# A change to a kernel

A Trainium2 kernel in Tile. Each change is traced through the code before it is run; then its result is given, and at the end why.

## The inputs

From the reference program:

~~~python
D_MODEL = 1024
BATCH = 1
SEQ = 512
DEPTH = 2
N_A_LAYERS = DEPTH // 2
N_B_LAYERS = DEPTH - N_A_LAYERS
CHUNK = 128
GMLP_WIDTH = 2 * D_MODEL
GMLP_GROUPS = 16
GMLP_GROUP_DIM = GMLP_WIDTH // GMLP_GROUPS
N_HEADS = 16
HEAD_DIM = D_MODEL // N_HEADS
Q_BLOCK = 128
FFN_HIDDEN = -(-8 * D_MODEL // (3 * 256)) * 256
EPS = 1e-6
DEPTH_2 = 1
D_PLE = 256
M_HEADS = 4
M_QK = 128
M_V = 256
M_WIDTH = M_HEADS * M_V
M_CHUNK = 64
CONV_W = 4
A_HEADS = 8
A_DH = 64
A_WIDTH = A_HEADS * A_DH
IDX_HEADS = 8
IDX_DH = 64
TOPK_MAX = 256
REL_BUCKETS = 32
REL_MAX_DIST = 128
D_MIX = M_WIDTH + A_WIDTH
PROJ_SIZES = [
    M_HEADS * M_QK,
    M_HEADS * M_QK,
    M_WIDTH,
    M_WIDTH,
    M_WIDTH,
    2 * M_HEADS,
    A_WIDTH,
    A_WIDTH,
    A_WIDTH,
    A_WIDTH,
    IDX_HEADS * IDX_DH,
    IDX_DH,
    IDX_HEADS,
]
PROJ_TOTAL = int(sum(PROJ_SIZES))
SPLIT_POINTS = [int(v) for v in np.cumsum(PROJ_SIZES)[:-1]]
_drawn_inputs = setup_inputs
def setup_inputs(seed=0):
    out = dict(first_inputs(seed))
    for name, value in second_inputs(seed + 1).items():
        if name != "x":
            out[name + "_2"] = value
    return out
def setup_inputs(seed=0):
    import zlib
    import numpy as np
    out = dict(_drawn_inputs(seed))
    spreads = {}
    factors = {'pre_mix_g': 2.991,
     'post_ffn_g': 2.735,
     'a_b_in': 8.0,
     'a_ln_g': 8.0,
     'a_ln_b': 48.082,
     'kv_ada_b': 7.92,
     'kv_norm_g': 3.852,
     'k_norm_g': 8.0,
     'b_q_norm_g': 6.575,
     'rel_bias_2': 3.218,
     'm_norm_2': 3.551}
    for name, (base, spread) in spreads.items():
        noise = np.random.default_rng([zlib.crc32(name.encode()), seed]).standard_normal(out[name].shape)
        drawn = base * np.exp(spread * noise) if base else spread * noise
        out[name] = __import__('jax').numpy.asarray(drawn.astype(out[name].dtype))
    for name, factor in factors.items():
        out[name] = (out[name] * factor).astype(out[name].dtype)
    return out
~~~

## The kernel

This version passes the check below. Parts that the changes do not touch are left out, as marked.

~~~python
from contextlib import ExitStack
import math
import numpy as np
import concourse.bass as bass
from concourse import mybir
F32 = mybir.dt.float32
F32R = mybir.dt.float32r
BF16 = mybir.dt.bfloat16
AF = mybir.ActivationFunctionType
ALU = mybir.AluOpType
AX = mybir.AxisListType
P = 128
# ... lines 13 to 15 left out
KD = 8
GW = 2048
FH = 2816
KF = 22
EPS = 1e-6
RAW = 4
# ... lines 22 to 26 left out
NKB = 8
# ... lines 28 to 31 left out
GU = (0, 3)
DT = (4, 4)
# ... lines 34 to 55 left out
def _vecs(parts):
    out, at = [], 0
# ... lines 58 to 62 left out
def _bucket(dist):
    me = 16
# ... lines 65 to 78 left out
        for at, v in pairs:
# ... lines 80 to 151 left out
def body(tc, nc, a):
    V, S_, G, PE = nc.vector, nc.scalar, nc.gpsimd, nc.tensor
    with ExitStack() as es:
        pc = es.enter_context(tc.tile_pool(name="c", bufs=1))
        pw = es.enter_context(tc.tile_pool(name="w", bufs=4))
        ph = es.enter_context(tc.tile_pool(name="h", bufs=16))
        pt_ = es.enter_context(tc.tile_pool(name="t", bufs=TB))
        psm = es.enter_context(tc.tile_pool(name="sm", bufs=8))
        ps = es.enter_context(tc.tile_pool(name="ps", bufs=4, space=bass.MemoryType.PSUM))
        dr = es.enter_context(tc.tile_pool(name="dr", bufs=1, space=bass.MemoryType.DRAM))
# ... lines 162 to 167 left out
        def tile_of(pool, tag, dt=F32, n=512, bufs=None, p=P):
            kw = {} if bufs is None else {"bufs": bufs}
            return pool.tile([p, n], dt, tag=tag, name=nm(tag), **kw)[:]
        def T(dt=F32):
            return tile_of(pt_, "t", dt)
        def H(dt=F32R):
            return tile_of(ph, "h", dt)
        def small():
            return tile_of(psm, "sm", n=32)
        def junk():
            return tile_of(pc, "junk", BF16)
        def acc():
            return tile_of(ps, "acc")
        def tp():
            return tile_of(ps, "tp")
# ... lines 183 to 187 left out
        def row(src):
            t = tile_of(prow[0], "row", bufs=nrow[0])
            nc.sync.dma_start(t, src.broadcast_to((P, 512)))
            return t
        def scratch(shape, dt=F32):
            return dr.tile(shape, dt, name=nm("scr"))
# ... lines 194 to 201 left out
        modc = pc.tile([P, 112], F32, name="modc")
        gcol = pc.tile([P, 8 * 12], F32, name="gcol")
        kgain = pc.tile([P, 1], F32, name="kgain")
        cact = []
# ... lines 206 to 208 left out
        def load_w(src, n=1024):
            raw = tile_of(pw, "raw", n=1024, bufs=RAW)
            nc.sync.dma_start(raw[:, 0:n], src)
            return raw
        def wsplit(src, n=1024, share=0, alloc=None, raw=None):
            if raw is None:
                raw = load_w(src, n)
            hi, lo = [alloc(F32R) if alloc else tile_of(pw, q, F32R, 1024) for q in ("whi", "wlo")]
            S_.activation(hi[:, 0:n], raw[:, 0:n], AF.Copy)
            lo_n[0] += 1
            e = G if share and lo_n[0] % share == 0 else V
            e.tensor_sub(lo[:, 0:n], raw[:, 0:n], hi[:, 0:n].bitcast(F32))
            return hi, lo
        ADA = []
        for l in range(2):
            for v in ((2, 4, 3, 5) if l == 0 else (1, 0, 2, 4, 3, 5)):
                ADA += [(l * 48 + v * 8 + j) for j in range(8)]
            if l == 0:
# ... lines 227 to 248 stand in the diff
                    if len(done) % 8 == 0:
                        V.tensor_add(modc[:, col - 7:col + 1], modc[:, col - 7:col + 1], vc("adab", col - 7, 8))
                ada_next[0] += 1
        def need(c0):
            while c0 + 7 not in done:
                fill()
            return modc[:, c0:c0 + 8]
        gnext = [0]
        def newg():
            g = gcol[:, gnext[0] * 8:gnext[0] * 8 + 8]
            gnext[0] += 1
            return g
        def gain(csc, gname):
            sc = need(csc)
            g = newg()
            V.scalar_tensor_tensor(g, sc, 1.0, vc(gname, 0, 8), ALU.add, ALU.mult)
            return g
        def gb_row(cg, gname):
            gm = need(cg)
            g = newg()
            V.tensor_mul(g, gm, vc(gname, 0, 8))
            pt = tp()
            PE.transpose(pt[0:8, 0:P], g, ident[:])
            r = T()[0:8, 0:P]
            S_.activation(r, pt[0:8, 0:P], AF.Copy)
            scr = scratch([8, P])
            nc.sync.dma_start(scr[:], r)
            t = tile_of(pc, "gb", n=D)
            nc.sync.dma_start(t, scr[:].rearrange("j p -> (j p)").unsqueeze(0).broadcast_to((P, D)))
            return t
        def rsq(out, ss, scale):
            S_.activation(out, ss, AF.Sqrt, bias=epsc[0:out.partition_size(), :], scale=scale)
            V.reciprocal(out, out)
        def norm_rows(xr, out):
            ss = small()
            for h in range(2):
                S_.activation(junk(), xr[h], AF.Square, accum_out=ss[:, h:h + 1])
# ... lines 286 to 289 left out
        def to_T(ts, xn, g, sh, hi, lo, js=range(KD), spill=None):
# ... lines 291 to 293 left out
            for q, j in enumerate(js):
# ... lines 295 to 297 left out
                src = pt[:, (q % per) * n:(q % per + 1) * n]
                for i, t in enumerate(ts):
                    PE.transpose(src[:, i * P:(i + 1) * P], xn[t][j // 4][:, (j % 4) * P:(j % 4 + 1) * P], ident[:])
                if g is None:
                    S_.activation(hi[j][:, c], src, AF.Copy)
                    V.tensor_sub(lo[j][:, c], src, hi[j][:, c].bitcast(F32))
                    continue
                if spill is not None and q % per == per - 1:
                    raw, f = T(), T()
                    part = [(j - per + 1 + i, slice(i * n, (i + 1) * n)) for i in range(per)]
                    for i, s in part:
                        S_.activation(f[:, s], pt[:, s], AF.Identity, scale=g[:, i:i + 1], bias=sh[:, i:i + 1])
                    V.tensor_copy(raw, pt)
                    nc.gpsimd.dma_start(spill[j - per + 1:j + 1, :, c].rearrange("j p n -> p j n"), b3(raw, per))
                    for i, s in part:
                        V.tensor_copy(hi[i][:, c], f[:, s])
                        V.tensor_sub(lo[i][:, c], f[:, s], hi[i][:, c].bitcast(F32))
                if spill is not None:
                    continue
                if f is None:
                    f = T()
                fj = f[:, (q % per) * n:(q % per + 1) * n]
                if sh is None:
                    S_.activation(fj, src, AF.Copy, scale=g[:, j:j + 1])
                else:
                    S_.activation(fj, src, AF.Identity, scale=g[:, j:j + 1], bias=sh[:, j:j + 1])
                V.tensor_copy(hi[j][:, c], fj)
                V.tensor_sub(lo[j][:, c], fj, hi[j][:, c].bitcast(F32))
        def hpair():
            return [H() for _ in range(KD)], [H() for _ in range(KD)]
# ... lines 328 to 331 left out
        def gemm_a(h, w, n, evac, m=P, group=0, nfill=0, share=0):
            hi, lo = h
            i = 0
            while i < n:
                run = list(range(i, min(n, i + (group if i == 0 and group else 1))))
                ws, accs = [], []
                if len(run) == 1:
                    ws.append(wsplit(w[i], KD * m, share))
                    accs.append(tp() if group and i == group else acc())
                    fill(nfill if i >= 10 or not group else 0)
                    for k in range(KD):
                        mm3(accs[0][0:m], ws[0][0][:, k * m:(k + 1) * m], ws[0][1][:, k * m:(k + 1) * m],
                            hi[k], lo[k], k == 0, k == KD - 1)
                else:
                    raws = []
                    for q in run:
                        accs.append(acc())
                        raws.append(load_w(w[q], KD * m))
                        ws.append([tile_of(pw, q_, F32R, 1024) for q_ in ("whi", "wlo")])
                        S_.activation(ws[-1][0], raws[-1], AF.Copy)
                    for nh, c in enumerate((slice(0, 256), slice(256, 512))):
                        for k in range(KD):
                            for (wh, _), pt in zip(ws, accs):
                                PE.matmul(pt[:, c], wh[:, k * P:(k + 1) * P], hi[k][:, c], start=nh == k == 0, stop=False)
                                PE.matmul(pt[:, c], wh[:, k * P:(k + 1) * P], lo[k][:, c], start=False, stop=False)
                        for (wh, wl), pt, raw in zip(ws, accs, raws):
                            if nh == 0:
                                V.tensor_sub(wl, raw, wh.bitcast(F32))
                            for k in range(KD):
                                PE.matmul(pt[:, c], wl[:, k * P:(k + 1) * P], hi[k][:, c], start=False,
                                          stop=nh == 1 and k == KD - 1)
# ... lines 363 to 369 stand in the diff
            for gi in groups:
                tm = nch if head and gi == groups[0] else tail if gi == groups[-1] else 0
                accs = [acc() for _ in range(NT)]
                def part(t, c, wh, wl):
                    for kk in range(2):
                        k = 2 * c + kk
                        mm3(accs[t], hi[k][:, t * P:(t + 1) * P], lo[k][:, t * P:(t + 1) * P],
# ... lines 377 to 390 stand in the diff
                for t in range(NT):
                    for c, wh, wl in ws:
                        part(t, c, wh, wl)
                    evac(gi, t, accs[t])
        def chunks_a(h, w, n, evac):
            hi, lo = h
            def chunk(q):
                st = []
                def step(ws, k):
                    if k == 0:
                        st.append(acc())
                    c = slice(k * P, (k + 1) * P)
                    mm3(st[0], ws[0][:, c], ws[1][:, c], hi[k], lo[k], k == 0, k == KD - 1)
                    if k == KD - 1:
                        evac(q, st[0])
                return w[q], KD, step
            return [chunk(q) for q in range(n)]
        def chunks_b(h, w, g, kt, evac):
            hi, lo = h
            accs = []
            def chunk(c):
                def step(ws, n):
                    t, kk = n // 2, n % 2
                    k = 2 * c + kk
                    if k == 0:
                        accs.append(acc())
                    r = slice(t * P, (t + 1) * P)
                    o = slice(kk * 512, (kk + 1) * 512)
                    mm3(accs[t], hi[k][:, r], lo[k][:, r], ws[0][:, o], ws[1][:, o], k == 0, k == kt - 1)
                    if k == kt - 1:
                        evac(g, t, accs[t])
                return w[g, c], 2 * NT, step
            return [chunk(c) for c in range(kt // 2)]
        def between(chunks, share=1):
            todo = [(i, ch[2], n) for i, ch in enumerate(chunks) for n in range(ch[1])]
            ws = {}
            owed = [0.0]
            def go(n=None):
                owed[0] = len(todo) if n is None else owed[0] + n
                while owed[0] >= 1 and todo:
                    owed[0] -= 1
                    i, step, k = todo.pop(0)
                    for j in (i, i + 1):
                        if j < len(chunks) and j not in ws:
                            ws[j] = wsplit(chunks[j][0], share=share)
                    step(ws[i], k)
            return go
        def split(f, alloc=None, scale=1.0, out=None):
            h, l = out or [(alloc or H)(F32R) for _ in range(2)]
            S_.activation(h, f, AF.Copy, scale=scale)
            if scale == 1.0:
                V.tensor_sub(l, f, h.bitcast(F32))
            else:
                V.scalar_tensor_tensor(l, f, scale, h.bitcast(F32), ALU.mult, ALU.subtract)
            return h, l
        def post(gb, xsrc, xdst, alloc, done):
            ss = small()
            yg = {}
            def evac(g, t, pt):
                yg[t, g] = T()
                S_.activation(junk(), pt, AF.Square, accum_out=ss[:, 2 * t + g:2 * t + g + 1])
                V.tensor_mul(yg[t, g], pt, gb[:, g * 512:(g + 1) * 512])
                if g == 1:
                    rows = slice(t * P, (t + 1) * P)
                    xr = [alloc(), alloc()]
                    for h in range(2):
                        nc.sync.dma_start(xr[h], xsrc[rows, h * 512:(h + 1) * 512])
                    r = ss[:, 8 + t:9 + t]
                    V.tensor_add(r, ss[:, 2 * t:2 * t + 1], ss[:, 2 * t + 1:2 * t + 2])
                    rsq(r, r, 1.0 / D)
                    for h in range(2):
                        V.scalar_tensor_tensor(xr[h], yg[t, h], r, xr[h], ALU.mult, ALU.add)
                        nc.gpsimd.dma_start(xdst[rows, h * 512:(h + 1) * 512], xr[h])
                    xn = [yg[t, 0], yg[t, 1]]
                    norm_rows(xr, xn)
                    done(t, xn)
            return evac
        def halves(h, mod, spill=None):
            xn, gs = {}, []
            def done(t, n):
                if not gs:
                    gs.extend(mod())
                xn[t] = n
                if t % 2:
                    to_T((t - 1, t), xn, *gs, *h, spill=spill)
            return done
        def ffn(l, h, xsrc, xdst, gb, nxt):
            with tc.tile_pool(name=f"f{l}", bufs=44) as pf:
                def F(dt=F32):
                    return tile_of(pf, "s", dt)
                hh, hl = [], []
                pend = {}
                def evac(i, pt):
                    if i % 2 == 0:
                        pend[0] = T()
                        S_.activation(pend[0], pt, AF.Silu)
                    else:
                        s = pend[0]
                        V.tensor_mul(s, s, pt)
# ... lines 490 to 498 stand in the diff
        plscr = scratch([NT, 2, P, 512])
        accs = [acc() for _ in range(NT)]
        h = hpair()
        with tc.tile_pool(name="l0", bufs=20) as p0:
            prow[0] = p0
            def L(dt=F32):
                return tile_of(p0, "s", dt)
            def L2(dt=F32):
                return tile_of(p0, "d", dt, D, bufs=11)
            EVA = (0, 0)
# ... lines 509 to 514 left out
            for k in range(2):
                wpl.append(load_w(a["w_pl"][k, 0]))
# ... lines 517 to 528 left out
            bscr = scratch([8, 640])
            ada0, raws = {}, {}
            for k in range(PRE):
                ada0[k] = [ada_load(col, L2()) for col in (8 + k, k)]
                if k < 4:
                    raws[k] = load_w(a["w_v"][0, k // 2] if k % 2 == 0 else a["w_u"][k // 2])
# ... lines 535 to 537 left out
            ss = small()
            def embed(t, g):
# ... lines 540 to 543 left out
                ple[t, g] = T()
# ... lines 545 to 548 left out
            def norm2(t):
# ... lines 550 to 552 left out
                for i in range(4):
# ... lines 554 to 557 left out
                    else:
                        S_.activation(c, c, AF.Copy, scale=ri)
            def squares(t):
                for q in range(2):
                    S_.activation(junk(), xn[t][q], AF.Square, accum_out=ss[:, 2 * t + q:2 * t + q + 1])
# ... lines 563 to 572 left out
                cact.append(tile_of(pca, "cact", n=D))
# ... lines 574 to 655 left out
            def ev_u0(i, pt, alloc):
                us[i] = alloc()
                S_.activation(us[i], pt, AF.Gelu_apprx_tanh, bias=vc("bu", i))
# ... lines 659 to 662 left out
            gemm_b(h, a["w_v"], range(1, 4), KD, ev_v, nfill=2, raws=early_w)
            mv = small()
            for t in range(NT):
                V.bn_aggr(mv[:, 2 * t:2 * t + 2], stats[:, t, :, :])
            S_.activation(mv[:, 8:12], mv[:, 1:8:2], AF.Sqrt, bias=epsc[:], scale=1.0)
            V.reciprocal(mv[:, 8:12], mv[:, 8:12])
            def layer_norm(g):
                gr, br = row(a["lng"][g]), row(a["lnb"][g])
                for t in range(NT):
                    v = vt[t, g]
                    V.scalar_tensor_tensor(v, v, mv[:, 2 * t:2 * t + 1], gr, ALU.subtract, ALU.mult)
                    V.scalar_tensor_tensor(v, v, mv[:, 8 + t:9 + t], br, ALU.mult, ALU.add)
            tril = p0.tile([P, P], F32, tag="tril", name="tril", bufs=1)
# ... lines 676 to 678 left out
            def ready(g):
                rows[g] = L()
                nc.sync.dma_start(rows[g], a["wsT"][g])
                V.tensor_mul(b3(rows[g], 4), b3(rows[g], 4), tril[:].unsqueeze(1).broadcast_to((P, 4, P)))
                layer_norm(g)
            def ev_u(i, pt):
# ... lines 685 to 690 left out
                if i not in us:
                    ev_u0(i, pt, T)
# ... lines 693 to 697 left out
                y = T()
                V.tensor_add(b3(y, NT), b3(sp, NT), rows["bs"][:, o].unsqueeze(1).broadcast_to((P, NT, P)))
# ... lines 700 to 703 left out
                yh.append(both[0])
                yl.append(both[1])
            def ev_u1(i, pt):
                for j in range(NU) if i == LATE else ():
                    ev_u(j, None)
                if i < LATE:
                    ev_u0(i + NU, pt, T)
                    late.append(i + NU)
# ... lines 712 to 714 left out
                    late.clear()
                    ev_u(i + NU, pt)
            late = []
            gemm_a(h, a["w_u"][NU:], 16 - NU, ev_u1, share=0)
            gb = gb_row(16, "qmg0")
            hf = hpair()
            gemm_b((yh, yl), a["w_ao"], range(2), 16,
                   post(gb, xs[0], xs[1], L, halves(hf, lambda: (gain(32, "pfg0"), need(24)))), tail=4,
                   nfill=1.5)
        xkeep = {}
# ... lines 725 to 732 stand in the diff
        def headnorm(out, alloc):
            st = {}
            def evac(g, t, pt):
                if t == 0:
                    st[g] = (tile_of(pc, "hn", n=64, bufs=2), {}, tile_of(pc, "gb", n=D))
                ss, raw, sq = st[g]
                sq = sq[:, (t % 2) * 512:(t % 2 + 1) * 512]
                S_.activation(sq, pt, AF.Square)
                raw[t] = alloc(g, t)
                V.reduce_sum(ss[:, t * 8:t * 8 + 8], b3(sq, 8), AX.X)
                S_.activation(raw[t], pt, AF.Copy)
                if t == NT - 1:
                    rsq(ss[:, 32:64], ss[:, 0:32], 1.0 / 64)
                    for q in range(NT):
                        r = ss[:, 32 + q * 8:40 + q * 8]
                        V.tensor_mul(b3(raw[q], 8), b3(raw[q], 8), r.unsqueeze(2).broadcast_to((P, 8, 64)))
                        out[q, g] = raw[q]
            return evac
        def vsplit(g, t, pt, alloc, done):
            for q in range(2):
                o = alloc(g * 2 + q, t)
                ov = o.rearrange("p (a b d) -> p a b d", a=2, b=4)
                src = pt[:, q * 256:(q + 1) * 256].rearrange("p (a b d) -> p a b d", a=2, b=2)
                S_.activation(ov[:, :, 0:4:3, :], src, AF.Copy)
                V.tensor_sub(ov[:, :, 1, :], src[:, :, 0, :], ov[:, :, 0, :].bitcast(F32))
                V.tensor_sub(ov[:, :, 2, :], src[:, :, 1, :], ov[:, :, 3, :].bitcast(F32))
                done(g * 2 + q, t, o)
        def logsig(out, xin, n, tmpa):
            V.scalar_tensor_tensor(tmpa, xin, -1.0, xin, ALU.mult, ALU.max)
            S_.activation(tmpa, tmpa, AF.Exp, scale=-1.0)
            S_.activation(tmpa, tmpa, AF.Ln, bias=onec[0:n, :], scale=1.0)
# ... lines 764 to 767 left out
        VL = 3
        FL1 = (10, 0, 2, 3, 2)
        FL2 = (1, 4, 3, 2, 1)
        FL3 = (0, 4, 1, 3, 4)
        def pt_tiles(pool, bufs=1):
            return [pool.tile([P, 1280], F32R, tag=f"pt{q}", name=nm("pt"), bufs=bufs)[:] for q in range(2)]
        TOP, BOT = slice(0, 64), slice(64, 128)
        def stack(src, alloc):
            s0, s1 = alloc(F32R), alloc(F32R)
            for a_, me, ot in ((s0, TOP, BOT), (s1, BOT, TOP)):
# ... lines 778 to 797 stand in the diff
            for t in range(NT):
                PE.transpose(pt[:, t * P:(t + 1) * P], d[t, pr // 4][:, c:c + P], ident[:])
            return pt
        def ptiles(palloc, hd):
            p1, p2, p3 = (palloc(hd) for _ in range(3))
            return [p2[:, 384:512], p1[:, 0:256], p2[:, 0:384], p3]
        def attention(heads, prep, vd, md, palloc, ptalloc, out, go, FILL, done=None):
            qk = {}
            def scores(hd):
                pr, hv = hd // 2, hd % 2
                qs_, kh, kl = qk[pr][hv]
                st, st01 = small(), None
                bias, ptile = ahead.pop(hd)
                ptile = ptile or ptiles(palloc, hd)
                for i in SO:
# ... lines 813 to 824 left out
                    for q, (c0, c1, m) in enumerate(bias(i, p)):
# ... lines 826 to 828 left out
                    S_.activation(p, p, AF.Exp, scale=-1.0, bias=last, accum_out=st[:, 8 + i:9 + i])
                return ptile, st
            def normalise(ptile, st):
                for i in range(NT):
                    V.reciprocal(st[:, 12 + i:13 + i], st[:, 8 + i:9 + i])
                    if i in NA:
                        S_.activation(ptile[i], ptile[i], AF.Copy, scale=st[:, 12 + i:13 + i])
# ... lines 836 to 851 left out
            def values(hd, pts, o):
                hv, hq = hd % 2, hd % 4
                me = slice(64 * hv, 64 * hv + 64)
                ot = slice(64 - 64 * hv, 128 - 64 * hv)
                po = tp()
                for q, pt in enumerate(pts):
# ... lines 858 to 861 left out
                tmp = T()
                S_.activation(tmp[me], po[ot], AF.Copy)
                V.tensor_add(o[me], po[me], tmp[me])
            heads = list(heads)
# ... lines 866 to 872 left out
            for n, hd in enumerate(heads):
# ... lines 874 to 884 left out
                    normalise(*pend)
                go(FILL[3])
                if hd % 2 == 0:
                    o = out(hd // 2)
                values(hd, pts, o)
                if hd % 2 and done:
                    done(hd // 2)
                go(FILL[4])
            go()
        with tc.tile_pool(name="x", bufs=1) as px:
# ... lines 895 to 901 stand in the diff
                for pr in range(4 * g, 4 * g + 4):
                    pt = pair_t(kt_, pr)
# ... lines 904 to 911 stand in the diff
                if q < 2:
                    vt_[t, q] = o
                else:
                    nc.gpsimd.dma_start(vscr[(q - 2) * NT + t], o.bitcast(F32))
            gemm_b(hk, a["w_k"], range(2), KD, headnorm(kt_, ka), head=True, hshare=KH, then={1: lambda: kdone(0)})
            dcol = []
            dscr = scratch([16, 512])
            def forget():
                raw = load_w(a["w_f"], KD * 16)[:, 0:KD * 16]
                w3 = tile_of(pw, "whi", F32R, 1024)[:, 0:KD * 48]
                wv, rv = (q.rearrange("p (k n) -> p k n", k=KD) for q in (w3, raw))
# ... lines 923 to 926 left out
                for k in range(KD):
                    for q in range(2):
                        PE.matmul(pt[0:48], w3[:, k * 48:(k + 1) * 48], hk[q][k], start=k == q == 0,
                                  stop=k == KD - 1 and q == 1)
                f, f2, f3, dd, on = (tile_of(px, "q", bufs=8) for _ in range(5))
                G.memset(on[0:16], 1.0)
                S_.activation(f2[0:16], pt[32:48], AF.Copy)
                V.scalar_tensor_tensor(f[0:16], pt[0:16], vc("fb", 0)[0:16, :], f2[0:16], ALU.add, ALU.add)
                logsig(f2[0:16], f[0:16], 16, f3[0:16])
                V.tensor_tensor_scan(dd[0:16], on[0:16], f2[0:16], 0.0, ALU.mult, ALU.add)
                V.tensor_scalar_mul(f[0:16], dd[0:16], -1.0)
                nc.sync.dma_start(dscr[:], f[0:16])
            forget()
# ... lines 940 to 958 stand in the diff
            os_ = {}
            oh, ol = {}, {}
            def oa(pr):
                os_[pr] = H(F32)
                return os_[pr]
            def md_fox(hd):
                dr_ = row(dscr[hd:hd + 1, :])
                dg = T()
                G.tensor_add(b3(dg, NT), b3(dr_, NT), cmask[:].unsqueeze(1).broadcast_to((P, NT, P)))
                def bias(i, p):
                    r = [(0, i * P, dr_[:, 0:i * P])] if i else []
                    return r + [(i * P, (i + 1) * P, dg[:, i * P:(i + 1) * P])]
                return bias, None
            gates = {}
            def gated(pr):
                gates[pr, "n"] = gates.get((pr, "n"), 0) + 1
                if gates[pr, "n"] == 2:
                    s = gates[pr]
                    V.scalar_tensor_tensor(s, s, 1.0, os_[pr], ALU.add, ALU.mult)
                    oh[pr], ol[pr] = split(s, H, 0.5)
            def pair_done(pr):
                gated(pr)
                if pr in (VL, VL + 2):
                    q = 2 + (pr - VL) // 2
                    for t in range(NT):
                        vt_[t, q] = tile_of(px, "v", F32R, bufs=8)
                        nc.sync.dma_start(vt_[t, q].bitcast(F32), vscr[(q - 2) * NT + t])
            def ev_g(pr, pt):
                s = T() if pr > 3 else H(F32)
                S_.activation(s, pt, AF.Tanh, scale=0.5)
                gates[pr] = s
                gated(pr)
            def qk(dt):
                return tile_of(px, "qk", dt, bufs=NQB)
            def pa(hd):
                return H(F32) if hd % 2 else T()
            def fprep(pr):
                q, k = stack(pair_t(qt_, pr), qk), kload(pr)
                return (q[0], *k[0:2]), (q[1], *k[2:4])
            attention(range(8), fprep, vt_, md_fox, pa, lambda: pt_tiles(px), oa,
                      between(chunks_b(hx, a["w_q"], 1, KD, headnorm(qt_, qa)) + chunks_a(hx, a["w_g"], NG, ev_g)), FL1, pair_done)
            gb = gb_row(64, "qmg1")
            gf, sf = gain(80, "pfg1"), need(72)
            hf = []
            def fox_done(t, n):
                if t == 1:
                    hf.extend(hpair())
# ... lines 1006 to 1008 left out
            ev_wo = post(gb, xs[2], xs[3], lambda: tile_of(px, "hm", F32, bufs=16), fox_done)
            attention(range(8, 16), fprep, vt_, md_fox, lambda hd: qa(0, 0) if hd % 2 else T(),
                      lambda: pt_tiles(px), oa,
                      between(chunks_a(hx, a["w_g"][NG:], 8 - NG, lambda i, pt: ev_g(i + NG, pt))
                              + chunks_b((oh, ol), a["w_o"], 0, KD, ev_wo)), FL2, pair_done)
            gemm_b((oh, ol), a["w_o"], range(1, 2), KD, ev_wo, tail=4, share=OS)
        h = []
        def nxt1():
            h.extend(hpair())
            return halves(h, lambda: (vc("nin", 0, 8), None))
        ffn(1, hf, xs[3], xs[4], lambda: gb_row(88, "qfg1"), nxt1)
        with tc.tile_pool(name="z", bufs=NZ) as pz:
            prow[0] = pz
            nrow[0] = 3
            def Z(dt=F32):
                return tile_of(pz, "s", dt, n=516)[:, 0:512]
            def qk2(dt):
                return tile_of(pz, "qk", dt, bufs=NQK)
            bscr2 = scratch([8, P * 640])
            for hd in range(8):
                nc.sync.dma_start(bscr2[hd].rearrange("(p m) -> p m", p=P), bscr[hd:hd + 1, :].broadcast_to((P, 640)))
            iq, ik, gt = [], [], []
            def ev_ix(i, pt):
                if i < 4:
                    iq.append(stack(pt, Z))
                else:
# ... lines 1035 to 1037 left out
                    ik.append(split(k_, Z))
                    gt.append(T())
                    V.tensor_scalar_add(gt[0][64:128], pt[64:128], vc("bgate", 0)[64:128, :])
            gemm_a(h, a["w_ix"], 5, ev_ix, group=4)
            g = gt[0]
            iwt = T()
            S_.activation(iwt[0:12], g[96:108], AF.Copy, scale=8.0 ** -0.5)
# ... lines 1045 to 1050 left out
            lf, lt, la, lm, on = T(), T(), T(), T(), T()
# ... lines 1052 to 1054 left out
            V.tensor_tensor_scan(lt[0:4], on[0:4], lf[0:4], 0.0, ALU.mult, ALU.add)
            S_.activation(la[0:4], g[64:68], AF.Copy)
            V.tensor_sub(la[0:4], la[0:4], lt[0:4])
            V.tensor_tensor_scan(lm[0:4], on[0:4], la[0:4], 0.0, ALU.mult, ALU.max)
            V.tensor_add(lt[0:4], lt[0:4], lm[0:4])
            V.tensor_scalar_mul(lm[0:4], lm[0:4], -1.0)
            mscr = scratch([4, 512])
            nc.sync.dma_start(mscr[:], lm[0:4])
            am = pc.tile([P, 2, NT, 4], F32, name="am")
            def gates_T():
                pt = tp()
                for q, src in enumerate((la, lt)):
                    for t in range(NT):
                        o_ = (q * NT + t) * 4
                        PE.transpose(pt[:, o_:o_ + 4], src[0:4, t * P:(t + 1) * P], ident[0:4, 0:4])
                V.tensor_copy(am[:], pt[:, 0:32].rearrange("p (q t h) -> p q t h", q=2, t=NT))
                S_.activation(am[:, 1, :, :], am[:, 1, :, :], AF.Exp, scale=-1.0)
# ... lines 1072 to 1090 stand in the diff
            gemm_a(h, a["w_aqk"], 2, ev_a, share=2)
            masks = {}
            ikh, ikl = ik[0]
            for i in range(1, NT):
                n = (i + 1) * P
                qs = slice(i * P, (i + 1) * P)
                sc = Z()[:, 0:n]
                for hd in range(8):
                    qs_ = iq[hd // 2][hd % 2]
                    sp = tp()
                    PE.matmul(sp[:, 0:n], qs_[:, qs], ikh[:, 0:n], start=True, stop=False)
                    PE.matmul(sp[:, 0:n], qs_[:, qs], ikl[:, 0:n], start=False, stop=True)
                    r = T()[:, 0:n]
                    S_.activation(r, sp[:, 0:n], AF.Relu, scale=0.125)
# ... lines 1105 to 1107 left out
                    else:
                        V.scalar_tensor_tensor(sc, r, w, sc, ALU.mult, ALU.add)
                V.tensor_add(sc[:, n - P:n], sc[:, n - P:n], cmask[:])
                masks[i] = sc
            gemm_a(h, a["w_aqk"][2:8], 6, lambda i, pt: ev_a(i + 2, pt), share=0)
            gemm_b(h, a["w_av"], range(1), KD, lambda g, t, pt: vsplit(0, t, pt, lambda q, t: Z(F32R), aset), share=2)
            az = []
            def silu2(pt):
                s = T()
                S_.activation(s, pt, AF.Tanh, scale=0.5)
                V.scalar_tensor_tensor(s, s, 1.0, pt, ALU.add, ALU.mult)
                return s
            def ev_az(i, pt):
                s = Z()
                S_.activation(s, pt, AF.Tanh, scale=0.5)
                V.scalar_tensor_tensor(s, s, 1.0, pt, ALU.add, ALU.mult)
                az.append(s)
            gemm_a(h, a["w_az"], 4, ev_az, share=1)
            for i in range(1, NT):
                sc = masks[i]
                st = small()
# ... lines 1129 to 1131 left out
                V.tensor_scalar(sc, sc, -2e38, NEG, ALU.is_gt, ALU.mult)
            os_ = {}
            def md_dsa(hd):
                t = tile_of(prow[0], "row", bufs=3)
                b = bscr2[hd:hd + 1, :]
                nc.sync.dma_start(t, bass.AP(b.tensor, b.offset + 127, [[639, P], [1, 512]]))
                ptile = ptiles(lambda hd: Z() if hd % 2 else T(), hd)
                for i, p in enumerate(ptile):
# ... lines 1140 to 1145 left out
            hscr = scratch([4, P, 512])
            gscr = scratch([NT, 2, P, 512])
            gg = {}
            mnr = {}
            def ev_o(g, t, pt):
                if t == 0:
                    mnr[0] = row(a["mnorm"][g])
                s = Z()
                S_.activation(s, pt, AF.Tanh, scale=0.5)
                V.scalar_tensor_tensor(s, s, 1.0, mnr[0], ALU.add, ALU.mult)
                gg[t, g] = s
            def ev_z(g, t, pt):
# ... lines 1158 to 1164 stand in the diff
            attention(range(8), aprep, av, md_dsa, None, lambda: pt_tiles(pz, 2), oa2,
                      between(chunks_b(h, a["w_mo"], 0, KD, ev_o) + chunks_b(h, a["w_mz"], 0, KD, ev_z)), FL3)
            for pr in range(4):
                o = os_[pr]
                V.scalar_tensor_tensor(o, o, 0.5, az[pr], ALU.mult, ALU.mult)
                nc.sync.dma_start(hscr[pr], o)
            def moz(g):
                gemm_b(h, a["w_mo"], [g], KD, ev_o, share=1)
                gemm_b(h, a["w_mz"], [g], KD, ev_z, share=3)
            mqk = []
            def ev_qk(i, pt):
                c = T()
                j, isk = i // 2, i % 2
                w = [vc("conv", tap * 8 + isk * 4 + j) for tap in range(4)]
                S_.activation(c, pt, AF.Copy, scale=w[3])
                for tap in range(3):
                    s = 3 - tap
                    V.scalar_tensor_tensor(c[:, s:512], pt[:, 0:512 - s], w[tap], c[:, s:512], ALU.mult, ALU.add)
                s = silu2(c)
                mqk.append(split(s, Z, 0.5 * 128 ** -0.5 if isk else 0.5))
            gemm_a(h, a["w_mqk"], 8, ev_qk, share=MQ)
# ... lines 1186 to 1188 left out
            def ev_mv(g, t, pt):
                for q in range(2):
                    o = tile_of(pz, "s", F32R, n=516)
# ... lines 1192 to 1194 left out
                    G.tensor_copy(o[:, 256:258], onec[:].broadcast_to((P, 2)))
                    mvt[t, g * 2 + q] = o
            num = {}
            def m_scores(hd):
# ... lines 1199 to 1202 left out
                for s in range(NT):
# ... lines 1204 to 1206 left out
                    w = T()
                    ac = am[:, 0, s, hd:hd + 1]
                    G.tensor_add(w[:, 0:P], mr[:, s * P:(s + 1) * P], cmT[:])
                    S_.activation(w[:, 0:P], w[:, 0:P], AF.Exp, bias=ac)
                    if n > P:
                        S_.activation(w[:, P:n], mr[:, (s + 1) * P:512], AF.Exp, bias=ac)
# ... lines 1213 to 1220 left out
            def m_values(hd, pp):
                g = hd // 2
                for t in range(NT):
# ... lines 1224 to 1231 left out
                    if hd % 2 == 0:
                        num[g, t] = T()
# ... lines 1234 to 1283 left out
            hx = []
# ... lines 1285 to 1393 left out
~~~

## The check

Each version is built for the chip and then run in the instruction-level simulator with its race detector on. The run must end, and the outputs must be finite and agree with the reference within bounds. A version can fail by a data race, a semaphore race, a deadlock, NaN or inf, wrong values, a read of memory that it has not written, or a refusal by the build. The simulator fills memory that was never written with NaN and refuses most reads of bytes that still belong to an earlier tile. Tile gives a tile its slot at its first write; tiles of one tag take their slots in the order in which the code first writes them, while other ready work may be reordered; a deadlock over slots is found when the kernel is built.

## Change 1, to the kernel above

~~~diff
--- before.py
+++ after.py
@@ -227,22 +227,34 @@
                 ADA += [96 + 8 + j for j in range(8)] + [96 + j for j in range(8)]
         ada_next = [0]
         done = []
-        def ada_load(col, raw=None):
+        def ada_load(col, raw=None, half=None):
+            if half:
+                raw = [half(), half()]
+                for q in range(2):
+                    nc.sync.dma_start(raw[q], a["ada"][col][:, q * 512:(q + 1) * 512])
+                return col, raw
             if raw is None:
                 raw = tile_of(pw, "raw", n=1024, bufs=RAW)
             nc.sync.dma_start(raw, a["ada"][col])
             return col, raw
         def ada(col, raw):
+            if isinstance(raw, list):
+                s = small()
+                for q in range(2):
+                    V.scalar_tensor_tensor(raw[q], raw[q], 1.0, cact[0][:, q * 512:(q + 1) * 512], ALU.mult, ALU.mult,
+                                           accum_out=s[:, q:q + 1])
+                V.tensor_add(modc[:, col:col + 1], s[:, 0:1], s[:, 1:2])
+                return
             V.scalar_tensor_tensor(raw, raw, 1.0, cact[0], ALU.mult, ALU.mult, accum_out=modc[:, col:col + 1])
         held = []
         frac = [0.0]
-        def fill(n=1):
+        def fill(n=1, half=None, depth=1):
             frac[0] += n
             while frac[0] >= 1:
                 frac[0] -= 1
                 if ada_next[0] < len(ADA):
-                    held.append(ada_load(ADA[ada_next[0]]))
-                if len(held) > 1 or ada_next[0] >= len(ADA) and held:
+                    held.append(ada_load(ADA[ada_next[0]], half=half))
+                if len(held) > depth or ada_next[0] >= len(ADA) and held:
                     col, raw = held.pop(0)
                     ada(col, raw)
                     done.append(col)
@@ -363,7 +375,7 @@
                 for q, pt in zip(run, accs):
                     evac(q, pt)
                 i += len(run)
-        def gemm_b(h, w, groups, kt, evac, head=False, tail=0, nfill=0, share=0, raws=(), hshare=1, then={}, each=None):
+        def gemm_b(h, w, groups, kt, evac, head=False, tail=0, nfill=0, share=0, raws=(), hshare=1, then={}, each=None, half=None):
             hi, lo = h
             nch = kt // 2
             groups = list(groups)
@@ -377,14 +389,14 @@
                             wh[:, kk * 512:(kk + 1) * 512], wl[:, kk * 512:(kk + 1) * 512], k == 0, k == kt - 1)
                 for c in range(nch - tm):
                     wh, wl = wsplit(w[gi, c], share=share, raw=raws.pop(0) if raws else None)
-                    if 0 < c < nch - 1:
-                        fill(nfill)
+                    if 0 < c < nch - (2 if half else 1):
+                        fill(nfill, half, 3 if half else 1)
                     for t in range(NT):
                         part(t, c, wh, wl)
                     if c == 0 and gi in then:
                         then[gi]()
                     if each:
-                        each()
+                        each(c)
                 ws = []
                 for c in range(nch - tm, nch):
                     ws.append((c, *wsplit(w[gi, c], share=hshare if tm == nch else share)))
@@ -490,9 +502,9 @@
                         a_, b_ = split(s, F)
                         hh.append(a_)
                         hl.append(b_)
-                gemm_a(h, a[f"w_gu{l}"], 2 * KF, evac, group=4, nfill=1.25, share=GU[l])
+                gemm_a(h, a[f"w_gu{l}"], 2 * KF, evac, group=4, nfill=1.5, share=GU[l])
                 gb = gb()
-                gemm_b((hh, hl), a[f"w_dn{l}"], range(2), KF, post(gb, xsrc, xdst, F, nxt()), tail=DT[l], nfill=2)
+                gemm_b((hh, hl), a[f"w_dn{l}"], range(2), KF, post(gb, xsrc, xdst, F, nxt()), tail=DT[l], nfill=1.5, half=None if l else lambda: H(F32))
         xs = [a["x"]] + [scratch([T_, D]) for _ in range(4)]
         early = ExitStack()
         pca = early.enter_context(tc.tile_pool(name="ca", bufs=1))
@@ -725,8 +737,12 @@
         hk = []
         xT = scratch([KD, P, 512])
         def nxt0():
-            hk.extend(hpair())
-            return halves(hk, lambda: (gain(104, "kvg"), need(96)), xT)
+            def mod():
+                while len(done) < len(ADA):
+                    fill()
+                hk.extend(hpair())
+                return gain(104, "kvg"), need(96)
+            return halves(hk, mod, xT)
         ffn(0, hf, xs[1], xs[2], lambda: gb_row(40, "qfg0"), nxt0)
         early.close()
         cmask = const("cmask", [P, P], "mask")
@@ -778,20 +794,18 @@
                 S_.activation(a_[me], src[me], AF.Copy)
                 V.tensor_sub(a_[ot], src[me], a_[me].bitcast(F32))
             return s0, s1
-        def spread(d, at, hi, lo):
-            for q, (src, half) in zip(at, ((hi, TOP), (lo, TOP), (hi, BOT), (lo, BOT))):
-                nc.gpsimd.dma_start(d[q].rearrange("(a p) n -> p a n", a=2),
-                                    src[half].unsqueeze(1).broadcast_to((64, 2, 512)))
         def loader(alloc, src, n, last):
             got = {}
             def load(pr):
                 for p_ in range(pr, min(pr + 2, last)):
                     if p_ not in got:
                         got[p_] = [alloc(F32R) for _ in range(n)]
-                        for q in range(n):
-                            nc.sync.dma_start(got[p_][q].bitcast(F32), src[p_, q])
+                        for q, half, s in src(p_):
+                            nc.sync.dma_start(got[p_][q][half].bitcast(F32), s)
                 return got[pr]
             return load
+        def keys(d, at):
+            return [(at[2 * hv + q], ot, d[q, me]) for hv, me in enumerate((TOP, BOT)) for q in range(2) for ot in (TOP, BOT)]
         def pair_t(d, pr):
             pt = tp()
             c = (pr % 4) * P
@@ -895,7 +909,7 @@
             prow[0] = px
             nrow[0] = 2
             kt_, qt_, vt_ = {}, {}, {}
-            kscr, vscr = scratch([8, 4, P, 512]), scratch([8, P, 512])
+            kscr, vscr = scratch([8, 2, P, 512]), scratch([8, P, 512])
             def ka(g, t):
                 return tile_of(px, "k", bufs=NKB)
             def kdone(g):
@@ -904,8 +918,9 @@
                     hi, lo = T(F32R), T(F32R)
                     S_.activation(hi, pt, AF.Copy, scale=kgain[:])
                     V.scalar_tensor_tensor(lo, pt, kgain[:], hi.bitcast(F32), ALU.mult, ALU.subtract)
-                    spread(kscr[pr], range(4), hi.bitcast(F32), lo.bitcast(F32))
-            kload = loader(lambda dt: tile_of(px, "k", dt, bufs=NKB), kscr, 4, 8)
+                    for q, part in enumerate((hi, lo)):
+                        nc.gpsimd.dma_start(kscr[pr, q], part.bitcast(F32))
+            kload = loader(lambda dt: tile_of(px, "k", dt, bufs=NKB), lambda pr: keys(kscr[pr], range(4)), 4, 8)
             def va(q, t):
                 return tile_of(px, "v", F32R, bufs=8) if q < 2 else tile_of(px, "q", F32R, bufs=8)
             def vdone(q, t, o):
@@ -940,19 +955,26 @@
             hx = [[tile_of(px, "hm", F32R, bufs=16) for _ in range(KD)] for _ in range(2)]
             gm, sm = gain(56, "pmg1"), need(48)
             spilled = []
-            def unspill():
-                j = len(spilled)
-                if j < KD:
-                    spilled.append(T())
-                    nc.sync.dma_start(spilled[j], xT[j])
-                if j:
-                    f = spilled[j - 1]
-                    S_.activation(f, f, AF.Identity, scale=gm[:, j - 1:j], bias=sm[:, j - 1:j])
-                    V.tensor_copy(hx[0][j - 1], f)
-                    V.tensor_sub(hx[1][j - 1], f, hx[0][j - 1].bitcast(F32))
+            def spill_load():
+                spilled.append(T())
+                nc.sync.dma_start(spilled[-1], xT[len(spilled) - 1])
+            def unspill(c):
+                if c in (0, 3):
+                    return
+                for _ in range(2):
+                    j = len(hdone)
+                    hdone.append(j)
+                    f = spilled[j]
+                    S_.activation(f, f, AF.Identity, scale=gm[:, j:j + 1], bias=sm[:, j:j + 1])
+                    V.tensor_copy(hx[0][j], f)
+                    V.tensor_sub(hx[1][j], f, hx[0][j].bitcast(F32))
+                    if len(spilled) < KD:
+                        spill_load()
+            hdone = []
+            for _ in range(3):
+                spill_load()
             gemm_b(hk, a["w_vv"], range(2), KD, lambda g, t, pt: vsplit(g, t, pt, va, vdone),
                    then={0: lambda: kdone(1)}, each=unspill)
-            unspill()
             def qa(g, t):
                 return tile_of(px, "q", bufs=8)
             gemm_b(hx, a["w_q"], range(1), KD, headnorm(qt_, qa), share=QS)
@@ -1072,19 +1094,14 @@
             av = {}
             def aset(q, t, o):
                 av[t, q] = o
-            ascr = scratch([4, 6, P, 512])
+            ascr = scratch([4, 4, P, 512])
             def ev_a(i, pt):
                 hi, lo = split(pt, T, (0.125, 1.0)[i % 2])
                 hi, lo = hi.bitcast(F32), lo.bitcast(F32)
                 d = ascr[i // 2]
-                if i % 2 == 0:
-                    for q, half in enumerate((TOP, BOT)):
-                        ot = (BOT, TOP)[q]
-                        nc.gpsimd.dma_start(d[3 * q, half], hi[half])
-                        nc.gpsimd.dma_start(d[3 * q, ot], lo[half])
-                else:
-                    spread(d, (1, 2, 4, 5), hi, lo)
-                if i == 1:
+                for q, part in enumerate((hi, lo)):
+                    nc.gpsimd.dma_start(d[2 * (i % 2) + q], part)
+                if i == 0:
                     columns()
                 if i == 3:
                     gates_T()
@@ -1158,7 +1175,11 @@
                 s = silu2(pt)
                 V.scalar_tensor_tensor(s, s, 0.25, gg[t, g], ALU.mult, ALU.mult)
                 nc.sync.dma_start(gscr[t, g], s)
-            qkload = loader(qk2, ascr, 6, 4)
+            def qsrc(pr):
+                d = ascr[pr]
+                return ([(0, TOP, d[0, TOP]), (0, BOT, d[1, TOP]), (3, BOT, d[0, BOT]), (3, TOP, d[1, BOT])]
+                        + keys(d[2:4], (1, 2, 4, 5)))
+            qkload = loader(qk2, qsrc, 6, 4)
             def aprep(pr):
                 t = qkload(pr)
                 return t[0:3], t[3:6]
~~~

### Trace

1. Hunks, in order.
   - `ada_load`/`ada`/`fill`: an optional form with two 512-wide tiles from `half()`, a `small()` for two partial sums, and a queue `depth`.
   - `gemm_b`: new `half`; fill range and depth depend on it; `each(c)` gets the chunk index.
   - `ffn`: `nfill` 1.5 in both gemms; layer 0 passes `half=lambda: H(F32)`, using tag "h" (16 slots).
   - `nxt0`: `hpair()` moves into `mod`, after a drain of `ADA`.
   - `spread` goes; `loader` takes (tile, half, source) triples; `keys` is new.
   - `kscr` becomes [8,2,P,512], `ascr` [4,4,P,512]; both hold plain hi and lo.
   - `unspill` runs two columns at c=1,2, with three loads ahead on tag "t".
   - `columns()` runs at i==0; `qsrc` is new.

2. Half tiles, operands. `raw[q]` is [128,512] F32 and `cact[0][:, q*512:(q+1)*512]` matches it. `accum_out=s[:, q:q+1]` writes columns 0 and 1 of a 32-wide tile, and `V.tensor_add(modc[:, col:col+1], s[:, 0:1], s[:, 1:2])` reads exactly those two. All are SBUF on the Vector engine. The Trainium skill says under VectorE that a same-engine read after write is not made safe by the pipeline drain; here the operands are tile accesses, so Tile emits the wait. The column sum equals the former single accumulation, apart from rounding.

3. Does the queue stay in order? `held.pop(0)` is FIFO, `done.append(col)` follows, and the bias add takes `col - 7:col + 1` when `len(done) % 8 == 0`. `ADA` comes in ascending groups of eight, so a deeper queue delays the adds without misaligning them. An item loaded before `half` was used is not a list, so `isinstance(raw, list)` sends it to the old branch. Mixed entries work.

4. Slots of "h". In layer 0, `hf` holds all 16 during `gemm_a`. The first `half()` comes in `gemm_b`, whose operands are `hh`, `hl` from tag "s". The DMA therefore waits for the last `gemm_a` matmul, which depends only on earlier loads. With depth 3 the queue reaches 4 entries before a pop, so at most 8 half tiles: they fit in 16. A leftover full raw tile in `held` occupies one of RAW=4 "raw" slots and is popped within the first few half fills, while weights use the other three.

5. Fill count for layer 0's `gemm_b`: kt=22, nch=11. Group 0 has c=1..8, eight fills; group 1 has tail 4, so c=1..6, six fills; 14*1.5=21. `gemm_a` gives i=10..43, 34*1.5=51. The earlier printed ones are w_v 3*2*2=12 and w_ao (6+3)*1.5=13.5. Sum 97.5, so 97 trips against `len(ADA)` = 32+16+48 = 96. The 97th trip pops without loading; with depth 3, two entries (four "h" tiles) could remain. Would `hpair()` then starve?

6. `mod` first runs `while len(done) < len(ADA): fill()`. On each trip `ada_next[0] >= len(ADA) and held` pops one, so a queue of two drains in two trips and frees four slots. If loads remained, `fill()` takes "raw" tiles, at most 4 held at once before a pop, equal to RAW; each next load waits only on a Vector read already issued. This relies on `done` counting `ADA` columns alone. The columns `8 + k, k` of `ada0` are outside `ADA`, and the lines that finish them are left out; whether they also enter `done` is not shown. That remains an open doubt, not a finding.

7. `mod` timing. `done(t, n)` calls `gs.extend(mod())` at t=0, before `to_T` at t=1 expands `*h`. `h` is the same list object `hk`, extended in place by two lists. So unpacking sees both. `early.close()` follows the whole ffn, after the drain's last read of `cact`. For layer 1 `half` is None and nothing is left to fill.

8. `small()` slots. `post`'s `ss` lives across group 0 and group 1 while half fills take short-lived tiles from the 8. Slots come from the free pool, so the long-lived tile holds one and the others turn over as each `tensor_add` finishes.

9. `unspill`. w_vv has kt=8, nch=4, groups 0 and 1, no tail: `each` sees c=0..3 twice. c=1 and 2 act, two columns each: j=0,1 / 2,3 / 4,5 / 6,7, all 8 before `gemm_b(hx, ...)`. `spilled` starts at 3; at j=0 it grows to 4, at j=4 to 8, then stops. `spilled[j]` exists each time, and `spill_load` reads `xT[len(spilled) - 1]` after the append, the matching index. `hdone` is defined before the first call. The removed trailing `unspill()` has no work left.

10. Slots of "t" there: three spills, plus `hi`, `lo` of `kdone(1)` at group 0, c=0. `TB` is left out, but `post` with `halves` already keeps `yg[0..3,0]`, `yg[0,1]`, `yg[1,1]`, `raw`, `f` live, eight tiles. Five fit.

11. `kscr`. Old: d[0] was hi TOP in both halves, d[1] lo TOP, d[2] hi BOT, d[3] lo BOT. `keys` gives tile `at[2 * hv + q]`, each `ot`, from `d[q, me]`: hv=0,q=0 tile 0 from hi TOP; hv=0,q=1 tile 1 from lo TOP; hv=1,q=0 tile 2 from hi BOT; hv=1,q=1 tile 3 from lo BOT. The same contents. Each tile gets both 64-row halves, so no row stays unwritten. Store on gpsimd and load on sync touch one tracked DRAM tile, so the load waits for the store's semaphore. The Trainium skill states that DMAs are not ordered by queue; the dependency, not the queue, closes this.

12. `ascr`. i even writes d[0], d[1]; i odd writes d[2], d[3]. `qsrc`: tile 0 TOP=hi TOP, BOT=lo TOP; tile 3 BOT=hi BOT, TOP=lo BOT, equal to the old `d[3 * q, half]` and `d[3 * q, ot]`. Keys (1,2,4,5) equal the old spread. All six tiles are written in full. First-write order becomes 0,3,1,2,4,5, six per pair as before. `NQK` is left out, but every load waits only on earlier pairs' tiles.

13. `columns()` at i==0: its body is left out. The printed `iwt` and `g` are written before `gemm_a` of w_aqk, so the earlier call has those inputs.

14. Weighing. The riskiest access is the 16-slot `hpair()` after half tiles used "h"; the line `while len(done) < len(ADA)` closes it, subject to the unseen bookkeeping of `done`, whose failure would be a starved slot and a build deadlock. No printed line shows a fault, so a pass is forecast.

Verdict before the run: it passes the check (chance of passing: 77 in 100).

### Result

The version passed the check.

## Why change 1 passed

A near version deadlocked:

~~~text
DeadlockException: Deadlock detected!
Tile cmaskT_13685 (needed by I-13686, InstDMACopy from kernel.py::186) is waiting for a slot of tag 'mask' of pool 'c' (bufs=1); all of that tag's slots are held by cmask_5464.
Tile h803_4391 (needed by I-5300, InstTensorCopy from kernel.py::325) is waiting for a slot of tag 'h' of pool 'h' (bufs=16); all of that tag's slots are held by h797_4385, h798_4386, h799_4387, h800_4388, h801_4389, h802_4390, h805_4393, h806_4394, h807_4395, h808_4396, h809_4397, h810_4398, h932_5047, h933_5048, h935_5055, h936_5056.
[cut]
~~~

From that version to this one:

~~~diff
--- before.py
+++ after.py
@@ -738,6 +738,10 @@
         xT = scratch([KD, P, 512])
         def nxt0():
-            hk.extend(hpair())
-            return halves(hk, lambda: (gain(104, "kvg"), need(96)), xT)
+            def mod():
+                while len(done) < len(ADA):
+                    fill()
+                hk.extend(hpair())
+                return gain(104, "kvg"), need(96)
+            return halves(hk, mod, xT)
         ffn(0, hf, xs[1], xs[2], lambda: gb_row(40, "qfg0"), nxt0)
         early.close()
~~~

The easiest place to break is the "h" tag, bufs=16. `half=lambda: H(F32)` puts ada halves there, and `to_T` then needs all 16 slots for `hpair()`.

The near version shows the break. Printed fills total 12 + 13.5 + 51 + 21 = 97.5, so 97 trips against 96 ADA columns. With `depth` 3 the last load leaves three entries, and the 97th trip pops one. Two entries remain, which are four half tiles. The message shows h932, h933, h935 and h936.

The other twelve holders, h797–h802 and h805–h810, fit hi[0..5] and lo[0..5]. h803 is then hi[6], blocked at the spill branch's `V.tensor_copy(hi[i][:, c], f[:, s])`. In the near version `need(96)` does not force out the last layer-1 columns, so their `ada` reads come only after the code that needs `hk`. Those reads also first-write a `small()` tile in code order, which likely stops them moving ahead. The cmaskT line is likely a consequence.

`while len(done) < len(ADA): fill()` runs before the first `to_T` that writes `hk` and pops both entries, freeing the four slots. Tile gives a slot at first write, so moving `hk.extend(hpair())` is likely not decisive; neither edit was run alone. The rule comes from the check's text and the message.

On a chip. No chip run of this version is shown, and a pass in the simulator leaves that open.

The trace in hindsight. Steps 5 and 6 decided it. Step 5 counted 97 trips for 96 columns and two leftover entries in four "h" tiles, which is the near version's list of half tiles. Step 6 named the draining loop. 

Step 6 left open whether extra columns enter `done`. The pass suggests that the loop drains enough for this kernel, though the move of `hpair()` was not run apart from it and the bookkeeping itself is still not printed. Step 5 counted only the printed early fills; the message's four half tiles agree with its count. Steps 10, 12 and 13 rested on left-out sizes or bodies, and the pass bears them out only for this build.

To carry over. When prefetched tiles borrow a tag whose slots a later stage needs in full, count the loads and pops to the end, and check that the queue is emptied in code order before that stage's first writes.
